# A change to a kernel

A Trainium2 kernel in raw Bass. Each change is traced through the code before it is run; then its result is given, and at the end why.

## The inputs

From the reference program:

~~~python
D_MODEL = 1024
BATCH = 1
SEQ = 256
DEPTH = 4
N_MIXERS = 3
CHUNK = 64
LN_EPS = 1e-5
RMS_EPS = 1e-6
L2_EPS = 1e-6
DN_ALPHA = (2 * DEPTH) ** 0.25
DN_BETA = (8 * DEPTH) ** -0.25
D_FF = ((8 * D_MODEL + 3 * 256 - 1) // (3 * 256)) * 256
GDN_DK = 128
GDN_DV = 128
GDN_HEADS = D_MODEL // GDN_DK
GDN_KEY = GDN_HEADS * GDN_DK
GDN_VAL = GDN_HEADS * GDN_DV
GDN_CONV = 4
GDN_QKV = 2 * GDN_KEY + GDN_VAL
GDN_IN = GDN_QKV + GDN_VAL + 2 * GDN_HEADS
HGRN_DK = 128
HGRN_HEADS = D_MODEL // HGRN_DK
HGRN_DV = D_MODEL // HGRN_HEADS
HGRN_IN = 4 * D_MODEL
GLA_HEADS = 4
GLA_KEY = D_MODEL // 2
GLA_DK = GLA_KEY // GLA_HEADS
GLA_VAL = D_MODEL
GLA_DV = GLA_VAL // GLA_HEADS
GLA_RANK = 16
GLA_TAU = 16.0
GLA_IN = 2 * GLA_KEY + 2 * GLA_VAL + GLA_RANK
N_GDN = (DEPTH + 2) // 3
N_HGRN = (DEPTH + 1) // 3
N_GLA = DEPTH // 3
F32 = jnp.float32
DEPTH_2 = 2
GROUP_WIDTH = D_MODEL // 4
HEAD_DIM = 64
N_HEADS_GROUP = GROUP_WIDTH // HEAD_DIM
D_MIX = 4 * GROUP_WIDTH
MOBA_TOPK = 3
def setup_inputs(seed=0):
    out = dict(first_inputs(seed))
    for name, value in second_inputs(seed + 1).items():
        if name != "x":
            out[name + "_2"] = value
    return out
def setup_inputs(seed=0):
    import zlib
    import numpy as np
    out = dict(_drawn_inputs(seed))
    spreads = {}
    factors = {'gdn_norm_w': 7.412,
     'hgrn_lb_logits': 8.0,
     'hgrn_norm_w': 8.0,
     'gla_b_gk': 6.282,
     'gla_norm_w': 8.0,
     'ssm_conv_b_2': 4.29,
     'ffn_conv_b_2': 3.595}
    for name, (base, spread) in spreads.items():
        noise = np.random.default_rng([zlib.crc32(name.encode()), seed]).standard_normal(out[name].shape)
        drawn = base * np.exp(spread * noise) if base else spread * noise
        out[name] = __import__('jax').numpy.asarray(drawn.astype(out[name].dtype))
    for name, factor in factors.items():
        out[name] = (out[name] * factor).astype(out[name].dtype)
    return out
~~~

## The kernel

This version passes the check below. Parts that the changes do not touch are left out, as marked.

~~~python
from contextlib import ExitStack
import numpy as np
import concourse.bass as bass
from concourse import mybir
F32 = mybir.dt.float32
F32R = mybir.dt.float32r
I32 = mybir.dt.int32
U32 = mybir.dt.uint32
ACT = mybir.ActivationFunctionType
ALU = mybir.AluOpType
AX = mybir.AxisListType
P = 128
T = 256
D = 1024
KT = D // P
# ... lines 16 to 21 left out
HI = 3
EXTRA = HI
SLOT = 2048
HALF = 128
ALL = slice(0, T)
# ... lines 27 to 43 left out
class Signal:
# ... lines 45 to 56 left out
    def tick(self, *key):
        self._value()
        self.n += 1
        loop = self.book.loop
        if key:
            self.book.marks[(self.name,) + key] = (self.n, loop and loop.name)
        return self.sem, 1
    def name_also(self, *key):
        self.book.marks[(self.name,) + key] = (self.n, None)
    def at(self, *key, ago=0):
        n, name = self.book.marks[(self.name,) + key] if self.book.written else \
            self.book.marks.get((self.name,) + key, (1, None))
        if name is not None:
            stride = self.book.strides.get((name, self.name), 0)
            loop = self.book.loop
            if loop is not None and loop.name == name:
                return self.sem, (n - ago * stride) + loop.i * stride
            n += stride * (self.book.strides.get((name, "count"), 1) - 1)
        return self.sem, n
    def now(self):
        return self.sem, self._value()
class Loop:
    def __init__(self, book, eng, name, count):
        self.book, self.eng, self.name, self.count = book, eng, name, count
    def __enter__(self):
        self.signals = []
        self.fori = self.eng.Fori(0, self.count)
# ... lines 84 to 86 left out
    def __exit__(self, *e):
        self.fori.__exit__(*e)
        self.book.loop = None
        self.book.strides[(self.name, "count")] = self.count
        for sig, n in self.signals:
            stride = sig.n - n
            self.book.strides[(self.name, sig.name)] = stride
            sig.n = n + self.count * stride
class Psum:
    def __init__(self, book, banks, sem):
        self.book, self.banks, self.sem = book, banks, sem
        self.next, self.uses, self.where = 0, [0] * 8, {}
    def claim(self, pe, *key, bank=None):
        b = self.next % 8 if bank is None else bank
        self.next += bank is None
        if self.uses[b]:
            pe.wait_ge(*self.book.marks.get(("free", b, self.uses[b]), (self.sem, 1)))
        self.uses[b] += 1
        self.where[key] = b, self.uses[b]
        return self.banks[b]
    def bank(self, *key):
        return self.banks[self.where[key][0]]
    def release(self, signal, *key):
        self.book.marks[("free",) + self.where[key]] = signal.sem, signal.n
N_QK, N_CONV = 8, 12
def units_in(kind):
    if kind == "gdn":
        u = [(4096, 16, "pair8", "ba", 0)]
        u += [(256 * i, 256, "cm", "conv", 2 * i) for i in range(12)]
        u += [(3072 + 256 * i, 256, "cm", "gate", 2 * i) for i in range(4)]
    elif kind == "hgrn":
        u = [(2048, 256, how, "v", 0) for how in ("tok0", "tok1")]
        u += [(2048 + 512, 256, how, "v", 1) for how in ("tok0", "tok1")]
        u += [(1024 + 256 * i, 256, "cm", "f", 2 * i) for i in range(4)]
        u += [(256 * i, 256, "cm", "qsilu", 2 * i) for i in range(4)]
        u += [(3072 + 256 * i, 256, "cm", "gate", 2 * i) for i in range(4)]
    elif kind == "gla":
        u = [(1024, 256, how, "v", 0) for how in ("tok0", "tok1")]
        u += [(1024 + 512, 256, how, "v", 1) for how in ("tok0", "tok1")]
        u += [(3072, 16, "row16", "gk", 0)]
        u += [(256 * i, 256, "cm", "qscaled", 2 * i) for i in range(2)]
        u += [(512 + 256 * i, 256, "cm", "k", 2 * i) for i in range(2)]
        u += [(2048 + 256 * i, 256, "cm", "gate", 2 * i) for i in range(4)]
    else:
        mla, sb, ssm = 768, 1120, 1888
        u = [(512, 256, how, "vv", 0) for how in ("tok0", "tok1")]
        u += [(mla, 192, "cq", "cq", 0), (mla + 192, 160, "ckv", "ckv", 0)]
        u += [(0, 256, "cm", "plain", 0), (256, 256, "cm", "plain", 2)]
        u += [(ssm, 256, "cm", "z", 0)]
        u += [(ssm + 256 + 256 * i, 256, "cm", "xbc", 2 * i) for i in range(2)]
        u += [(ssm + 768, 4, "row4", "dt", 0)]
        u += [(sb, 256, "cm", "plain", 10), (sb + 256, 256, "cm", "plain", 12)]
    return u
PT_LN, PT_CONV, PT_MISC, PT_SSM, PT_FFN = 0, 1, 3, 4, 5
PT_TILES = 9
# ... lines 142 to 145 left out
def build(nc, A, out, book, layers=len(CHAIN)):
    book.restart()
    with ExitStack() as ctx:
# ... lines 149 to 201 left out
        at = mats[:, 8:16, :]
# ... lines 203 to 207 left out
        xh = over("xh", [P, KT, T], "inv")
        xl = over("xl", [P, KT, T], "xn")
# ... lines 210 to 235 left out
        def pj2(i):
            return flat(pj[:, i:i + 2, :])
# ... lines 238 to 265 left out
        def halves(ap, lv, which):
            return ap.rearrange("p h (n two c) -> p h n two c", two=2, c=1 << lv)[:, :, :, which, :]
# ... lines 268 to 282 left out
        pe_unit = signal("pe_unit")
        act_hi, dve_hi, dve_lo, pool_lo = map(signal, ("act_hi", "dve_hi", "dve_lo", "pool_lo"))
        act_proj, dve_conv = map(signal, ("act_proj", "dve_conv"))
# ... lines 286 to 290 left out
        pe_filler = signal("pe_filler")
        psum = Psum(book, banks, out_stored)
        sizes, hi_by, low_share = [], [], []
        def unit_plan(size, engine, share):
# ... lines 295 to 306 stand in the diff
                hi_slot.append(EXTRA if turn and n == 0 else (n - turn) % HI)
            for n in range(3 * F_STEPS):
                unit_plan(SLOT, "act", 8)
                hi_slot.append((1 - turn, EXTRA)[n] if n < 2 else (n - turn) % HI)
            order += range(first, first + n_in + 4)
            f0 = first + n_in + 4
            order += [f0 + 1, f0, *range(f0 + 2, f0 + 3 * F_STEPS)]
        slot_before, last_in, rank = [], {}, {"act": {}, "dve": {}, "low": {}, "pool": {}}
        for n, slot in enumerate(hi_slot):
            slot_before.append(last_in.get(slot))
            last_in[slot] = n
        for n in order:
            for what, of_this in ((hi_by[n], True), ("low", low_share[n] > 0), ("pool", low_share[n] < 8)):
                if of_this:
                    rank[what][n] = len(rank[what]) + 1
        def of_unit(sig, u, i=None):
            return sig.sem, u + 1 if i is None else i * RING + (u + 1)
        def high_part(u):
            return w_extra[:, 0:SLOT] if hi_slot[u] == EXTRA else w_hi[:, hi_slot[u], 0:SLOT]
        def hi_done(u, i=None):
            n = rank[hi_by[u]][u]
            return (act_hi if hi_by[u] == "act" else dve_hi).sem, n if i is None else i * RING + n
        def lo_done(u, i=None):
            return [(sig.sem, rank[what][u] if i is None else i * RING + rank[what][u])
                    for sig, what in ((dve_lo, "low"), (pool_lo, "pool")) if u in rank[what]]
        def loaded(u, i=None):
            n = u // RING + 1
            return w_loaded[u % RING], 32 * n if i is None else (i + n) * 32
        block = ctx.enter_context(nc.Block())
        PARAM_LOADS = []
        def param_rows(tile, row, src, width=P, col=0):
# ... lines 338 to 349 left out
        for half in range(2):
            param_rows(PT_MISC, R_MOBAG, A["moba_qk_g_2"].rearrange("l a c -> (l a) c"), 64, 64 * half)
            d = A["ssm_d_2"].rearrange("l (a b) -> (l a) b", b=2)[:, half:half + 1].rearrange("r (b c) -> r b c", b=1)
            PARAM_LOADS.append((stage[R_SSMD:R_SSMD + 4, PT_MISC * P + 64 * half:PT_MISC * P + 64 * half + 64]
# ... lines 354 to 364 left out
        for dst, col, name in ((head, 0, "gdn_a_log"), (head, 2, "gdn_dt_bias"), (hssm, 0, "ssm_a_log_2"), (hssm, 2, "ssm_dt_bias_2")):
            n = A[name].shape[1]
            for l in range(2):
                IN_LOADS.append((dst[0:n, col + l:col + l + 1], A[name][l:l + 1, :].rearrange("l h -> h l")))
        N_IN = len(IN_LOADS)
# ... lines 370 to 391 stand in the diff
                            wk, xk = w[:, k, c0:c0 + cw], xin[:, k, tokens]
                            m = nc.tensor.matmul(cols, *((wk, xk) if tokens == ALL else (xk, wk)),
                                                 start=(first and step == 0 and k == 0 and (j % 2 == 0)),
                                                 stop=(last and step == 2 and k == tiles - 1), skip_group_check=True)
                return m
            def token_products(u, bank, t, k0, tiles, moving, c=0, width=CHUNK, first=True, last=True, i=None,
                               high_ready=None, low_ready=None, low_last=True, after_high=None, steps=None, before_last=None):
                w_high = high_part(u).rearrange("p (k n) -> p k n", k=tiles)
                w_low = w_lo[:, u % RING, 0:SLOT].rearrange("p (k n) -> p k n", k=tiles)
                x_high, x_low = moving
                rows_of = slice(t * HALF, (t + 1) * HALF)
                pe.wait_ge(*hi_done(u, i))
                orders = [("high", w_high, x_high), ("x low", w_high, x_low), ("w low", w_low, x_high)]
                if steps:
                    orders = [next(o for o in orders if o[0] == what) for what in steps]
                elif low_ready and low_last:
                    orders[1:] = orders[:0:-1]
                for step, (what, w, xin) in enumerate(orders):
                    if step == 1 and after_high:
                        after_high()
                    if step == 2 and before_last:
                        before_last()
                    if what == "w low":
                        for low_part in lo_done(u, i):
                            pe.wait_ge(*low_part)
                    if what == "high" and high_ready:
                        pe.wait_ge(*high_ready)
                    if what == "x low" and low_ready:
                        pe.wait_ge(*low_ready)
# ... lines 421 to 425 left out
            def half_after_norm(u, bank, t, norm, rows_banks=(None, None), left_came=False, before_last=None):
                if not left_came:
                    rows_to_channels(norm, t, 0, rows_banks[0])
                left = token_products(u, bank, t, 0, 4, (xh, xl), first=True, last=False,
                                      high_ready=act_norm.at("x hi", norm, t, 0), low_ready=dve_norm.at("x lo", norm, t, 0),
                                      after_high=lambda: rows_to_channels(norm, t, 1, rows_banks[1]))
                right = token_products(u + 1, bank, t, 4, 4, (xh, xl), first=False, last=True, low_last=False, before_last=before_last,
                                       high_ready=act_norm.at("x hi", norm, t, 1), low_ready=dve_norm.at("x lo", norm, t, 1))
# ... lines 434 to 440 left out
            def pair_after_norm(u, banks_, norm, keys, third):
# ... lines 442 to 445 left out
                for m, key in zip(half_after_norm(u, banks_[1], 1, norm, left_came=True), keys):
                    m.then_inc(*pe_unit.tick(*key))
            def token_pair(u, banks_, keys):
                for kh in range(2):
# ... lines 450 to 452 left out
                    m.then_inc(*pe_unit.tick(*keys[kh]))
# ... lines 454 to 460 left out
            def stay_awake(n, bank=None):
                nonlocal fillers
                fillers += 1
                b = psum.claim(pe, "filler", fillers, bank=psum.next % 8 if bank is None else bank)
# ... lines 465 to 467 left out
                psum.release(pe_filler, "filler", fillers)
            def project(layer, kind, norm):
                nonlocal unit
                psum.next = 4
                for n, (c0, w, how, name, idx) in enumerate(units_in(kind)):
                    if how == "tok0":
                        keys = ("unit", layer, n), ("unit", layer, n + 1)
                        if n == 0:
                            pair = [psum.claim(pe, "proj", layer, n, t) for t in range(2)]
                            second = [psum.claim(pe, "proj", layer, 2, t) for t in range(2)] if kind != "four" else [None]
                            pair_after_norm(unit, pair, norm, keys, second[0])
                        else:
                            token_pair(unit, second, keys)
# ... lines 481 to 486 stand in the diff
                        for t in range(2):
                            for c in range(2):
                                rows_to_channels(norm, t, c)
                        ready = all_rows(norm)
                    b = psum.claim(pe, "proj", layer, n)
                    left, right = b[:, 0:T], b[:, T:2 * T]
                    outs = {"cm": [(left, 0, P, ALL), (right, P, P, ALL)],
                            "pair8": [(b[0:8, 0:T], 0, 8, ALL), (b[0:8, T:2 * T], 8, 8, ALL)],
                            "row16": [(b[0:16, 0:T], 0, 16, ALL)],
                            "row4": [(b[0:4, 0:T], 0, 4, ALL)],
                            "cq": [(left, 0, P, ALL), (b[0:64, T:2 * T], P, 64, ALL)],
                            "ckv": [(left, 0, P, ALL), (b[0:96, T:2 * T], 64, 96, ALL)]}[how]
                    products(unit, outs, KT, w, (xh, xl), **ready).then_inc(*pe_unit.tick("unit", layer, n))
# ... lines 500 to 504 left out
                    if kind == "gla" and n == 6:
# ... lines 506 to 519 left out
            def out_project(layer):
# ... lines 521 to 530 left out
                for c in range(2):
# ... lines 532 to 534 left out
                    m.then_inc(*pe_unit.tick("out", layer, c, 0))
                    unit += 1
                plain = CHAIN[layer][0] != "four"
                for t in range(2):
                    for c in range(2):
# ... lines 540 to 542 left out
                        m.then_inc(*(pe_unit.tick("out", layer, c, 1) if t else pe_norm.tick("out", layer, t, c)))
# ... lines 544 to 546 left out
            def down(layer, hi, lo, key, i, ready, first=False, between=None):
# ... lines 548 to 554 left out
                m.then_inc(*pe_unit.tick("down", layer, key))
                unit += 1
            def last_downs(layer, ready, between=None):
                nonlocal unit
                early = layer >= DEPTH
                def rows_of(n, t, c):
                    return token_products(unit + n, banks[2 * t + c], t, 0, 2, (hid_hi[:, 1 - n], hid_lo[:, 1 - n]), c=c,
                                          first=False, last=(n == 1))
# ... lines 563 to 568 left out
                if early:
                    rows_of(0, 1, 1).then_inc(*pe_unit.tick("down", layer, 9))
# ... lines 571 to 573 left out
                if not early:
                    rows_of(0, 1, 1).then_inc(*pe_unit.tick("down", layer, 9))
                rows_of(1, 1, 0).then_inc(*pe_norm.tick("down", layer, 1, 0))
                rows_of(1, 1, 1).then_inc(*pe_unit.tick("down", layer, "last"))
                unit += 2
            def ffn(layer, norm):
# ... lines 580 to 582 left out
                def gate_up(key, i, freed, between=None):
# ... lines 584 to 589 left out
                    m.then_inc(*pe_unit.tick("gate", layer, key))
# ... lines 591 to 596 left out
                    m.then_inc(*pe_unit.tick("up", layer, key))
                    unit += 1
                def first_gate_up():
# ... lines 600 to 603 left out
                    for m, key in zip(half_after_norm(unit, banks[1], 1, norm, (6, 7), left_came=True), ("gate", "up")):
                        m.then_inc(*pe_unit.tick(key, layer, 0))
                    unit += 2
                def hidden_to_channels(key, ago=0):
                    def run():
                        for t in range(2):
                            pe.wait_ge(*dve_ffn.at("hidden", layer, key, t))
                            for j in range(2):
                                m = nc.tensor.transpose(banks[6][:, j * T + t * HALF:j * T + (t + 1) * HALF],
                                                        hidt[:, t, j * P:(j + 1) * P], ident[:, :])
                        m.then_inc(*pe_ffn.tick("hidden T", layer, key))
# ... lines 615 to 617 left out
                def low(key, ago=0):
# ... lines 619 to 639 left out
            def conv_ffn(layer, norm):
                nonlocal unit
                def gate_up(par_, key, i, freed, parts_ready={}):
                    nonlocal unit
                    for part in range(2):
                        b = banks[4 + 2 * par_ + part]
                        if freed is not None:
                            pe.wait_ge(*freed[part])
                        products(unit, [(b[:, 0:T], 0, P, ALL), (b[:, T:2 * T], P, P, ALL)], KT, T, (xh, xl), i=i,
                                 **(parts_ready if part == 0 else {}))\
                            .then_inc(*pe_unit.tick("gate" if part == 0 else "up", layer, key))
# ... lines 651 to 678 left out
            def params_to_columns():
                pe.wait_ge(param_loaded, 16 * len(PARAM_LOADS))
                for g in range(3):
                    tiles = range(4 * g, min(4 * g + 4, PT_TILES))
# ... lines 683 to 707 left out
            def gdn_values(layer):
                for g in range(4):
                    b = psum.claim(pe, "v", layer, g)
                    pe.wait_ge(*act_proj.at("conv", layer, 11))
# ... lines 712 to 800 left out
            def gdn_correct(layer, lv, g):
# ... lines 802 to 805 left out
                for j in range(4 * g, 4 * g + 4):
                    c = (j % 4) * HALF2
                    if lv == 6:
                        m = nc.tensor.matmul(b[0:HALF2, c:c + HALF2], cx[HALF2:HALF, j, :], inv[HALF2:HALF, 16 + j, HALF2:HALF],
                                             start=True, stop=True)
                        continue
# ... lines 812 to 824 left out
            def gla_gates(layer):
                pe.wait_ge(*act_proj.at("gk", layer))
# ... lines 827 to 831 left out
                                             rows[0:16, 4, :], start=True, stop=True)
                    m.then_inc(*pe_gla.tick("gk", layer, g))
            def gla(layer, kind):
# ... lines 835 to 840 stand in the diff
                    b = psum.claim(pe, "diagonal", layer, g)
                    for j in range(4):
# ... lines 843 to 848 stand in the diff
                        if lv:
                            pe.wait_ge(*dve_gla.at("grown", layer, lv - 1, g))
                        if lv == 7:
# ... lines 852 to 857 left out
                            continue
                        for n in range(heads // 4):
                            b = psum.claim(pe, "level", layer, lv, g, n)
                            for j in range(4):
                                h, t0 = g * heads // 2 + 2 * n + j // 2, (j % 2) * HALF
                                for of_k, of_q in zip(blocks, blocks) if lv < 6 else (blocks,):
                                    m = nc.tensor.matmul(b[of_k, j * P + of_q.start:j * P + of_q.stop],
# ... lines 865 to 870 stand in the diff
                    pe.wait_ge(*dve_gla.at("masked", layer, WHOLE_BLOCKS - 1, g // 2))
                    pe.wait_ge(*act_gla.at("causal", layer, g // 2))
                    for j in (2 * g, 2 * g + 1):
                        h, v0, v1 = j if kind == "hgrn" else j // 2, vb[:, 0, j * P:(j + 1) * P], vb[:, 1, j * P:(j + 1) * P]
# ... lines 875 to 879 left out
                    if g:
                        head_norm(layer, g - 1, act_gla, pe_gla, kind == "gla")
                head_norm(layer, 3, act_gla, pe_gla, kind == "gla")
            def four_ahead(layer, n):
# ... lines 884 to 890 left out
                elif n == 5:
                    mla_products(layer)
                elif n == 6:
                    norm_sums(layer, 0)
                    norm_sums(layer, 1)
                elif n == 7:
# ... lines 897 to 939 left out
            def ssm_rows(layer):
# ... lines 941 to 947 left out
                pe.wait_ge(*act_proj.at("xbc", layer, 1))
# ... lines 949 to 958 left out
            def four(layer):
# ... lines 960 to 963 left out
                def stick_scores(h):
                    b = psum.claim(pe, "z", layer, h)
                    r = slice(64 * (h % 2), 64 * (h % 2) + 64)
                    pe.wait_ge(*act_proj.at("plain", layer, 12))
# ... lines 968 to 1007 left out
                for m in (0, 1, 3, 2):
# ... lines 1009 to 1011 left out
                    for h in range(4):
                        c = m * T + h * 64
                        last = values(b[64 * (h % 2):64 * (h % 2) + 64, (h // 2) * T:(h // 2 + 1) * T],
                                      vb[:, 0, c:c + 64], vb[:, 1, c:c + 64], mats[:, 4 * (m % 2) + h, :])
                    last.then_inc(*pe_four.tick("o", layer, m))
# ... lines 1017 to 1047 left out
        def _(sp):
            unit = 0
            def load(dst, src, i=None):
                nonlocal unit
                if unit >= RING:
                    sp.wait_ge(*of_unit(pe_unit, unit - RING, i))
                half = dst.shape[1] // 2
                for part in (slice(0, half), slice(half, 2 * half)):
                    sp.dma_start(dst[:, part], src[:, part]).then_inc(w_loaded[unit % RING], 16)
# ... lines 1057 to 1079 left out
            for layer, (kind, l) in enumerate(CHAIN[:layers]):
# ... lines 1081 to 1106 left out
                def ffn_load(what, s, i=None):
                    slot = ring[:, unit % RING, :]
                    step = s if i is None else i * 2 + s
# ... lines 1110 to 1146 left out
        def _(pool):
# ... lines 1148 to 1192 left out
            def split(count):
                nonlocal unit
                for _ in range(count):
                    if low_share[unit] < 8:
                        part = slice(sizes[unit] * low_share[unit] // 8, sizes[unit])
                        pool.wait_ge(*hi_done(unit))
                        g.tensor_tensor(w_lo[:, unit % RING, part], ring[:, unit % RING, part], high_part(unit)[:, part], ALU.subtract).then_inc(*pool_lo.tick())
# ... lines 1200 to 1225 left out
        def _(act):
            def run(sig, out_, in_, func, *key, **kw):
                nc.scalar.activation(out_, in_, func, **kw).then_inc(*sig.tick(*key))
            def log_exp_tables():
                nc.scalar.preload_act_table_set("natural_log_exp_and_others")
# ... lines 1231 to 1249 left out
            def rows_high(n, t, c):
                act.wait_ge(*pe_norm.at("xT", n, t, c))
                run(act_norm, xh[:, 4 * c:4 * c + 4, t * HALF:(t + 1) * HALF],
                    psum.bank("xT", n, t, c)[:, :].rearrange("p (k n) -> p k n", k=4), ACT.Copy, "x hi", n, t, c)
            unit = 0
            def cast(count=1, i=None):
                nonlocal unit
                for u in order[unit:unit + count]:
                    if hi_by[u] == "act":
                        n = sizes[u]
                        act.wait_ge(*loaded(u, i))
                        if slot_before[u] is not None:
                            act.wait_ge(*of_unit(pe_unit, slot_before[u], i))
                        nc.scalar.activation(high_part(u)[:, 0:n], ring[:, u % RING, 0:n], ACT.Copy).then_inc(*act_hi.tick())
                unit += count
            def project(layer, kind, l):
                for n, (c0, w, how, name, idx) in enumerate(units_in(kind)):
                    s = act_proj
                    if n + HI < len(units_in(kind)):
                        cast()
                    if how == "tok0":
                        continue
                    if how == "tok1":
                        act.wait_ge(*pe_unit.at("unit", layer, n))
                        for t in range(2):
                            b = psum.bank("proj", layer, n - 1, t)[:, :]
                            if name == "v":
                                run(s, vb[:, t, CHUNK * idx:CHUNK * (idx + 1)], b, ACT.Copy, "v", layer, idx)
                            else:
                                run(s, vb[:, t, :].rearrange("p (a n) -> p a n", a=2)[:, :, 0:T], b.rearrange("p (a n) -> p a n", a=2),
# ... lines 1280 to 1285 stand in the diff
                        four_ahead(layer, l, n)
                        continue
                    if name == "conv":
                        act.wait_ge(*dve_conv.at("conv", layer, idx // 2))
                        run(s, pj2(idx), pj2(idx), ACT.Silu, "conv", layer, idx // 2)
# ... lines 1291 to 1293 left out
                        continue
# ... lines 1295 to 1298 left out
                    if kind == "gdn" and n == N_CONV + 3:
                        act.wait_ge(*s.now())
                        log_exp_tables()
                        qk_rstds(layer, range(6))
                    act.wait_ge(*pe_unit.at("unit", layer, n))
                    if name == "ba":
                        run(s, rows[0:8, 2:4, :].rearrange("p a n -> p (a n)"), b[0:8, :], ACT.Copy, "ba", layer)
                    elif name == "gate" and kind == "gdn" and idx >= 4:
                        run(s, pj2(24 + idx), b[:, :], ACT.Copy, "gate in", layer, idx)
                    elif name == "gate":
                        run(s, pj2(24 + idx), b[:, :], ACT.Silu, "gate", layer, idx)
                    elif name == "f":
                        run(s, pj2(8 + idx), b[:, :], ACT.Copy, "f", layer, idx)
# ... lines 1312 to 1318 left out
                    elif name == "qscaled":
                        run(s, pj2(idx), b[:, :], ACT.Copy, "q", layer, idx, scale=128.0 ** -0.5)
                    elif name == "k":
                        run(s, pj2(4 + idx), b[:, :], ACT.Copy, "k", layer, idx)
                    elif name == "dt":
                        run(s, rows[0:4, 2, :], b[0:4, 0:T], ACT.Copy, "dt", layer)
                    elif name == "plain":
                        run(s, pj2(idx), b[:, :], ACT.Copy, "plain", layer, idx)
                    elif name == "cq":
                        run(s, pj[:, 6, :], b[:, 0:T], ACT.Copy)
                        run(s, pj[0:64, 7, :], b[0:64, T:2 * T], ACT.Copy, "cq", layer)
                    elif name == "ckv":
# ... lines 1331 to 1333 left out
                    elif name == "z":
                        run(s, pj2(16), b[:, :], ACT.Copy, "z in", layer)
                    psum.release(s, *key)
# ... lines 1337 to 1342 left out
                    if kind == "gdn" and n == 0:
                        act.wait_ge(*s.now())
                        decay_rows(layer, l)
# ... lines 1346 to 1353 stand in the diff
                    act.wait_ge(*pe_four.at("n2", layer, r))
                    if r >= 3:
                        act.wait_ge(*(dve_four.at("cn", layer) if r == 3 else dve_four.at("roped in", layer, r - 4)))
# ... lines 1357 to 1359 left out
                if n == 3:
                    act.wait_ge(*act_proj.now())
# ... lines 1362 to 1364 left out
                elif n == 4:
# ... lines 1366 to 1369 left out
                elif n == 5:
                    act.wait_ge(*act_proj.now())
                    for r in range(2):
                        run(s, nsq(r), pj2(2 * r), ACT.Square, "n2", layer, r)
                    mla_copies(layer)
                elif n == 6:
                    n_rstd(0)
                    n_rstd(1)
                elif n == 7:
                    for r in range(2, 6):
                        n_rstd(r)
                elif n == 8:
# ... lines 1382 to 1386 left out
                    act.wait_ge(*act_proj.now())
# ... lines 1388 to 1465 left out
            def ffn(layer):
                def step(par_, key, i=None):
                    cast(1, i)
                    for t in range(2):
                        act.wait_ge(*(pe_ffn.at("half", layer, key) if t == 0 else pe_unit.at("up", layer, key)))
# ... lines 1471 to 1493 left out
            def conv_ffn(layer):
                nonlocal unit
                def gated(par_, key, before, i=None):
                    cast(2, i)
                    act.wait_ge(*dve_ffn.at("conv gate", layer, key))
# ... lines 1499 to 1555 left out
            def gdn(layer, l):
# ... lines 1557 to 1577 left out
                def first(g):
# ... lines 1579 to 1601 left out
                for what, t in (("u0", 0), ("u1", 1)):
                    for g in range(2):
                        act.wait_ge(*pe_gdn.at(what, layer, g))
# ... lines 1605 to 1609 left out
            def gla_decays(layer, kind):
# ... lines 1611 to 1626 left out
                act.wait_ge(*(act_proj.at("f", layer, 6) if kind == "hgrn" else s.now()))
# ... lines 1628 to 1633 left out
                if kind == "hgrn":
# ... lines 1635 to 1642 left out
            def block_copies(layer, heads):
                s, hg = act_gla, heads // 2
                for lv in range(WHOLE_BLOCKS, 7):
                    c = 1 << lv
                    for g in range(2):
                        act.wait_ge(*dve_gla.at("masked", layer, WHOLE_BLOCKS - 1, g))
                        for n in range(hg // 2):
# ... lines 1650 to 1655 left out
                            psum.release(s, "level", layer, lv, g, n)
                for g in range(2):
                    act.wait_ge(*pe_gla.at("level", layer, 7, g))
                    run(s, across[:, g * hg:(g + 1) * hg, :],
# ... lines 1660 to 1665 stand in the diff
                    head_norms(layer, act_gla, pe_gla, dve_gla, False, 1.0 / 128 ** 2, bias=const[:, C_QSCALE:C_QSCALE + 1])
                else:
                    head_norms(layer, act_gla, pe_gla, dve_gla, True, 1.0 / 256)
            def four(layer, l):
# ... lines 1670 to 1673 left out
                for n in range(8 + 4):
                    if n < 8:
# ... lines 1676 to 1682 left out
                        psum.release(s, "score", layer, n)
# ... lines 1684 to 1744 left out
        def _(dve):
# ... lines 1746 to 1772 left out
            def split(count=1, i=None):
                nonlocal unit
                for u in order[unit:unit + count]:
                    n, share = sizes[u], sizes[u] * low_share[u] // 8
                    w, high = ring[:, u % RING, :], high_part(u)
                    if hi_by[u] == "dve":
                        dve.wait_ge(*loaded(u, i))
                        if slot_before[u] is not None:
                            dve.wait_ge(*of_unit(pe_unit, slot_before[u], i))
                        v.tensor_copy(high[:, 0:n], w[:, 0:n]).then_inc(*dve_hi.tick())
                    dve.wait_ge(*hi_done(u, i))
                    v.tensor_tensor(w_lo[:, u % RING, 0:share], w[:, 0:share], high[:, 0:share], ALU.subtract).then_inc(*dve_lo.tick())
                unit += count
            def hidden_parts(par_, *key):
                high, low, src = flat(hid_hi[:, par_]), flat(hid_lo[:, par_]), flat(hid[:, par_])
# ... lines 1788 to 1802 left out
            def angles(j):
                s = dve_setup
                turn = sq[:, 0:4, :]
# ... lines 1806 to 1827 left out
            def project(layer, kind, l):
                for n, (c0, w, how, name, idx) in enumerate(units_in(kind)):
# ... lines 1830 to 1849 left out
                    base, tiles, n_tiles = (0, (PT_CONV + l) * P, 24) if name == "conv" else \
# ... lines 1851 to 1853 left out
                    dve.wait_ge(*pe_unit.at("unit", layer, n))
# ... lines 1855 to 1860 left out
            def four_ahead(layer, l, n):
# ... lines 1862 to 1900 left out
                elif n == 9:
                    dve.wait_ge(*act_proj.at("dt", layer))
# ... lines 1903 to 1937 left out
            def residual(n, key, scale, t, c):
                if key[0] == "out":
                    dve.wait_ge(*(pe_norm.at("out", key[1], t, c) if t == 0 else pe_unit.at("out", key[1], c, 1)))
                    where = "out", key[1], t, c
                else:
                    dve.wait_ge(*(pe_norm.at("down", key[1], t, c) if (t, c) != (1, 1) else pe_unit.at("down", key[1], "last")))
                    where = "ffn", key[1], 2 * t + c
# ... lines 1945 to 1962 left out
            def layer_norm(n, key, next_kind):
# ... lines 1964 to 2007 left out
                last = n + 1 if to_rms else n
# ... lines 2009 to 2032 left out
            def ffn(layer, l):
# ... lines 2034 to 2036 left out
                def step(par_, key, i, f0):
# ... lines 2038 to 2047 left out
                    for part, what in enumerate(("gate", "up")):
# ... lines 2049 to 2051 left out
                        dve.wait_ge(*pe_unit.at(what, layer, key))
# ... lines 2053 to 2085 left out
            def head_norms(layer, sig, act_sig, pe_sig, both, w_col, w_step):
                dve.wait_ge(*(sig.at("gate", layer) if sig is dve_gdn else act_proj.at("gate", layer, 6)))
# ... lines 2088 to 2107 left out
            def decay_rows(layer, l):
                s = dve_gdn
                dve.wait_ge(*act_proj.at("ba", layer))
# ... lines 2111 to 2146 left out
            def gdn(layer, l):
# ... lines 2148 to 2192 left out
                def last_gates():
                    dve.wait_ge(*act_gdn.at("gate sigma", layer))
# ... lines 2195 to 2208 left out
            def gla(layer, kind, l):
# ... lines 2210 to 2219 left out
                if kind == "hgrn":
# ... lines 2221 to 2246 left out
                    dve.wait_ge(*act_proj.at("f", layer, 6))
# ... lines 2248 to 2269 left out
                dve.wait_ge(*act_proj.at("q", layer, 6 if kind == "hgrn" else 2))
                tt(s, flat(qd)[:, 0:n], flat(q), ratio[:, 0:n], ALU.mult, "q decayed", layer)
                due(len(units_in(kind)))
                hg = heads // 2
                def diagonal():
                    m = ident[:, :].rearrange("p (a n) -> p a n", a=1).to_broadcast([P, 4, P])
                    for g in range(hg):
# ... lines 2277 to 2279 left out
                        psum.release(s, "diagonal", layer, g)
                def grown(lv, g):
# ... lines 2282 to 2286 left out
                    for x, by, which in ((kg, wk, 0), (qg, wq, 1)):
                        x = halves(x, lv, which)
                        tt(s, x, x, by.rearrange("p h (n a) -> p h n a", a=1).to_broadcast(list(x.shape)), ALU.mult, "grown", layer, lv, g)
                def masked(lv, g):
                    c = 1 << lv
                    m = halves(level[:, lv:lv + 1, :].bitcast(U32), lv, 1).to_broadcast([P, 4, HALF2 // c, c])
                    for n in range(hg // 2):
                        h0 = g * hg + 2 * n
                        to = own[:, h0:h0 + 2, :, :].rearrange("p h t n -> p (h t) n")
# ... lines 2296 to 2302 stand in the diff
                        dve.wait_ge(*pe_gla.at("level", layer, lv, g, hg // 2 - 1))
                        if lv:
                            dve.wait_ge(*s.at("masked" if lv <= WHOLE_BLOCKS else "grown", layer, lv - 1, g))
# ... lines 2306 to 2311 left out
                head_norms(layer, s, act_gla, pe_gla, kind == "gla", PT_MISC * P + (R_HGRN if kind == "hgrn" else R_GLA),
                           kind == "gla")
            def four(layer, l):
                s = dve_four
                def stick(h):
# ... lines 2317 to 2319 left out
                    psum.release(s, "z", layer, h)
                def ssm_weights(g):
# ... lines 2322 to 2325 left out
                    psum.release(s, "bc", layer, g)
# ... lines 2327 to 2363 left out
                dve.wait_ge(*act_proj.at("z", layer))
# ... lines 2365 to 2437 left out
~~~

## The check

Each version is built for the chip and then run in the instruction-level simulator with its race detector on. The run must end, and the outputs must be finite and agree with the reference within bounds. A version can fail by a data race, a semaphore race, a deadlock, NaN or inf, wrong values, a read of memory that it has not written, or a refusal by the build. The simulator fills memory that was never written with NaN and refuses most reads of bytes that still belong to an earlier tile. The race detector takes semaphore waits and drains, with what follows from them, as order. Queue order serves between TensorE's matmuls and transposes, except in the row-tile case below; on another engine it does not order a compute instruction's write after an earlier compute instruction's read, whatever the distance. It also counts as data races, when nothing orders them, two engines on one PSUM bank and 32-partition quadrant, reads included; two matmuls from different row tiles of one tiling mode into one bank and quadrant; and two Pool instructions in which different Q7 cores both read or both write the same 16 partitions, the cores being counted from each operand's start partition. A wait on an engine's compute instruction covers its earlier compute instructions. Most reads of SBUF or PSUM bytes last written under another tensor's name are refused, padding included.

## Change 1, to the kernel above

~~~diff
--- before.py
+++ after.py
@@ -295,12 +295,14 @@
             sizes.append(size)
             hi_by.append(engine)
             low_share.append(share)
+        def late_gates(kind):
+            return kind in ("hgrn", "gla")
         order, hi_slot, turn = [], [], 0
         for layer, (kind, _) in enumerate(CHAIN[:layers]):
             n_in, first = len(units_in(kind)), len(sizes)
             for n, (_, w, *_) in enumerate(units_in(kind)):
                 unit_plan(KT * w, "act" if n < HI or kind == "four" else "dve", 2 if n >= (HI if layer else RING - 1) and kind == "gdn" else 8)
-                hi_slot.append((n - 1 - turn) % HI if n else EXTRA)
+                hi_slot.append(EXTRA if n == 0 or late_gates(kind) and n == n_in - 1 else (n - 1 - turn) % HI)
             turn = kind != "four"
             for n in range(4):
                 unit_plan(SLOT, "act" if turn and n == 0 else "dve", 8)
@@ -370,22 +372,28 @@
         @block.tensor
         def _(pe):
             unit = fillers = 0
-            def products(u, outs, tiles, width, moving, first=True, last=True, i=None, high_ready=None, low_ready=None):
+            def products(u, outs, tiles, width, moving, first=True, last=True, i=None, high_ready=None, low_ready=None,
+                         part=range(10 ** 6)):
                 n = tiles * width
                 w_high = high_part(u)[:, 0:n].rearrange("p (k n) -> p k n", k=tiles)
                 w_low = w_lo[:, u % RING, 0:n].rearrange("p (k n) -> p k n", k=tiles)
                 x_high, x_low = moving
-                pe.wait_ge(*hi_done(u, i))
+                if 0 in part:
+                    pe.wait_ge(*hi_done(u, i))
                 orders = [("high", w_high, x_high), ("w low", w_low, x_high), ("x low", w_high, x_low)]
                 if not high_ready:
                     orders[1:] = orders[:0:-1]
+                count = 0
                 for step, (what, w, xin) in enumerate(orders):
-                    if what == "w low":
+                    if what == "w low" and count in part:
                         for low_part in lo_done(u, i):
                             pe.wait_ge(*low_part)
                     ready = high_ready if what == "high" else low_ready if what == "x low" else None
                     for j, (cols, c0, cw, tokens) in enumerate(outs):
                         for k in range(tiles):
+                            count += 1
+                            if count - 1 not in part:
+                                continue
                             if ready and j == 0:
                                 for what_ready in ready(k):
                                     pe.wait_ge(*what_ready)
@@ -481,6 +489,8 @@
                         unit += 2
                         continue
                     if how == "tok1":
+                        continue
+                    if late_gates(kind) and n >= len(units_in(kind)) - 2:
                         continue
                     ready = {}
                     if n == 0:
@@ -835,6 +845,17 @@
                 heads = 8 if kind == "hgrn" else 4
                 q = pj[:, 0:heads, :]
                 k = yb_t[:, 0:8, :] if kind == "hgrn" else pj[:, 4:8, :]
+                n_in = len(units_in(kind))
+                def gate_part(which, part):
+                    nonlocal unit
+                    if 0 in part:
+                        psum.claim(pe, "proj", layer, n_in - 2 + which)
+                    b = psum.bank("proj", layer, n_in - 2 + which)
+                    m = products(unit, [(b[:, 0:T], 0, P, ALL), (b[:, T:2 * T], P, P, ALL)], KT, T, (xh, xl), part=part)
+                    if 6 * KT - 1 in part:
+                        m.then_inc(*pe_unit.tick("unit", layer, n_in - 2 + which))
+                        unit += 1
+                gate_part(0, range(0, 24 if kind == "hgrn" else 28))
                 pe.wait_ge(*act_proj.at("q", layer, 6 if kind == "hgrn" else 2))
                 pe.wait_ge(*act_gla.at("k", layer))
                 for g in range(heads // 2):
@@ -843,6 +864,8 @@
                         h, t = 2 * g + j // 2, slice((j % 2) * HALF, (j % 2 + 1) * HALF)
                         m = nc.tensor.matmul(b[:, j * P:(j + 1) * P], k[:, h, t], q[:, h, t], start=True, stop=True)
                     m.then_inc(*pe_gla.tick("diagonal", layer, g))
+                if kind == "hgrn":
+                    gate_part(0, range(24, 48))
                 pe.wait_ge(*dve_gla.at("q decayed", layer))
                 for lv in range(8):
                     for g in range(2):
@@ -865,6 +888,13 @@
                                                          k[:, h, t0 + of_k.start:t0 + of_k.stop],
                                                          qd[:, h, t0 + of_q.start:t0 + of_q.stop], start=True, stop=True)
                             m.then_inc(*pe_gla.tick("level", layer, lv, g, n))
+                        step = 2 * lv + g
+                        if kind == "hgrn" and step < 8:
+                            gate_part(1, range(6 * step, 6 * step + 6))
+                        if kind == "gla" and step < 2:
+                            gate_part(0, range(28 + 10 * step, 38 + 10 * step))
+                        elif kind == "gla" and step < 8:
+                            gate_part(1, range(8 * (step - 2), 8 * (step - 2) + 8))
                 psum.next = 4
                 for g in range(4):
                     b = psum.claim(pe, "o", layer, g)
@@ -1280,6 +1310,8 @@
                                     ACT.Copy, "vv", layer, idx)
                             psum.release(s, "proj", layer, n - 1, t)
                         continue
+                    if late_gates(kind) and n >= len(units_in(kind)) - 2:
+                        continue
                     key = ("proj", layer, n)
                     b = psum.bank(*key)
                     if name == "xbc":
@@ -1346,8 +1378,6 @@
                     if kind in ("hgrn", "gla") and (name, idx) in (("f", 6), ("k", 2)):
                         gla_decays(layer, kind)
                 act.wait_ge(*act_proj.now())
-                if kind in ("hgrn", "gla"):
-                    log_exp_tables()
             def four_ahead(layer, l, n):
                 s = act_four
                 def n_rstd(r):
@@ -1660,6 +1690,14 @@
                         psum.bank("level", layer, 7, g)[:, 0:hg * P].rearrange("p (h n) -> p h n", h=hg), ACT.Copy, "causal", layer, g)
                     psum.release(s, "level", layer, 7, g)
             def gla(layer, kind, l):
+                n_in = len(units_in(kind))
+                for n in (n_in - 2, n_in - 1):
+                    act.wait_ge(*pe_unit.at("unit", layer, n))
+                    run(act_proj, pj2(24 + units_in(kind)[n][4]), psum.bank("proj", layer, n)[:, :], ACT.Silu,
+                        "gate", layer, units_in(kind)[n][4])
+                    psum.release(act_proj, "proj", layer, n)
+                act.wait_ge(*act_proj.now())
+                log_exp_tables()
                 cast()
                 block_copies(layer, 8 if kind == "hgrn" else 4)
                 if kind == "hgrn":
@@ -2296,7 +2334,7 @@
                         scores = psum.bank("level", layer, lv, g, n)[:, :].rearrange("p (a n) -> p a n", a=4)
                         v.copy_predicated(halves(to, lv, 1), m, halves(scores, lv, 1)).then_inc(*s.tick("masked", layer, lv, g))
                         psum.release(s, "level", layer, lv, g, n)
-                dve.wait_ge(*pe_unit.at("unit", layer, len(units_in(kind)) - 1))
+                dve.wait_ge(*pe_unit.at("unit", layer, len(units_in(kind)) - 3))
                 diagonal()
                 for lv in range(7):
                     for g in range(2):
~~~

### Trace

1. Hunks in order.
- Plan: `late_gates` is true for hgrn and gla. The last input unit of those kinds moves to the `EXTRA` high slot.
- `products`: a `part` range selects which matmuls of a unit are issued. The waits for the high and low weights become conditional.
- PE `project`: the last two units (gates, idx 4 and 6) are skipped for late kinds.
- PE `gla`: `gate_part(which, part)` claims a bank at part 0 and ticks `pe_unit` at matmul 47. Its pieces are placed before the diagonal, after it, and between level steps.
- ACT `project`: skips those two units and drops `log_exp_tables()` at its end.
- ACT `gla`: first copies both gates with Silu into `pj2(24 + idx)`, releases their banks, then loads the tables.
- DVE `gla`: the wait before `diagonal()` goes from unit n_in-1 to unit n_in-3.

2. Unit counts. For hgrn, `units_in` gives 2+2+4+4+4 = 16, so gates 14 and 15 are late. For gla it gives 4+1+2+2+4 = 13, so 11 and 12 are late. `products` issues 3 steps x 2 outs x KT = 8, that is 48 matmuls. `if 6 * KT - 1 in part` tests 47.
- hgrn gate 0: ranges 0-23 and 24-47, complete. hgrn gate 1: `range(6 * step, 6 * step + 6)` for steps 0 to 7, the last being 42-47, complete.
- gla gate 0: 0-27, 28-37, 38-47, complete. gla gate 1: `8 * (step - 2)` for steps 2 to 7, the last 40-47, complete.
- The counts close. `unit` rises once per gate, so gate 1 is addressed only after gate 0 has ticked.

3. Do split products lose a weight wait? `if 0 in part: pe.wait_ge(*hi_done(u, i))` stands before the first piece. With `high_ready` None the orders are high, x low, w low, and `count` reaches 32 on entry to w low. For hgrn gate 0 the second piece covers 24-47, so `count in part` holds at 32. For hgrn gate 1 the piece must contain 32: step 5 covers 30-35, and it does. For gla gate 0, 28-37 contains 32. For gla gate 1, step 6 covers 32-39. Each low wait is issued before the first w low matmul; later ones follow on the same queue.

4. Accumulation. Each out has its own 256-column half of one bank, and `start` is set only at step 0, k 0, j 0. The second half then finds its bits clear and overwrites, as the Trainium skill says under the four PSUM rules. Matmuls of other groups run between the pieces. They would have to enter the same bank to disturb the bits, and the claims decide that; step 6 follows them.

5. High slots. For an hgrn layer after a layer with `turn` 1, unit 14 takes (14-1-1)%3 = 0 and unit 15 takes `EXTRA`, last used by unit 0. The output units take EXTRA, 0, 1, 2. Output unit 0 is cast by ACT in `cast()`, after the gate copies have waited for unit 15, so its `slot_before` wait is already met. Output unit 1 waits for unit 14 on DVE. Where DVE splits it depends on `due`, whose body is left out; no finding rests on it.

6. Bank rotation for hgrn, with real numbers. `project` sets `psum.next = 4`. The first pair and `second` take 4, 5, 6, 7; units 4 to 13 take ten more, so next = 18 if no other call claims by rotation in between. Then in PE `gla`:
- gate 0: claim 18, bank 2.
- `for g in range(heads // 2)`: four diagonals, claims 19-22, banks 3, 4, 5, 6. Gate 0 is then finished by `range(24, 48)`.
- step 0 (lv 0, g 0): `for n in range(heads // 4)` makes two claims, 23 and 24, banks 7 and 0.
- `gate_part(1, range(0, 6))`: claim 25, bank 1.
- step 1: 26, 27, banks 2, 3. step 2: 28, 29, banks 4, 5. step 3: 30, 31, banks 6, 7.
- step 4 (lv 2, g 0): 32, 33, banks 0 and 1.
Claim 33 reaches bank 1, held by gate 1. The absolute numbers do not matter: the eighth rotating claim after gate 1's own returns to its bank, and steps 1 to 4 make exactly eight.

7. Is gate 1's bank released by then? `claim` runs `pe.wait_ge(*self.book.marks.get(("free", b, self.uses[b]), ...))` before raising the use count, so the wait is for the release of gate 1's use. Once the book is written, that mark is the one from ACT `gla`: `psum.release(act_proj, "proj", layer, n)` with n = 15. The `act_proj` value it names comes from the Silu copy of unit 15, which follows `act.wait_ge(*pe_unit.at("unit", layer, n))`. That tick is issued only where 47 is in `part`, after step 7 (lv 3, g 1). At step 4 the PE has issued matmuls 0-23 of gate 1; 24-47 stand behind the blocked claim on the same queue. PE waits for ACT's release, and ACT waits for the PE's tick.

8. Could an unseen line change the rotation? The level loop is printed from `for lv in range(8)` through `m.then_inc(...)` and the new pieces, except for lines under `if lv == 7:`. The printed `psum.next = 4` is after the loop. The claims give no `bank=`. The lv 7 branch is not reached by step 4. Nothing printed breaks the cycle. Hgrn does occur: `N_HGRN = (DEPTH + 1) // 3` is 1.

9. Gate 0 of hgrn: bank 2 returns at step 1, claim 26. Unit 14 ticked after the diagonals, and ACT copies it before waiting for unit 15, so that claim can be granted. Banks 3 to 6 come back from DVE through `psum.release(s, "diagonal", layer, g)`, whose preceding wait is now only for unit 13. The moved wait therefore avoids an earlier cycle but does not touch gate 1's bank.

10. Gla, same test. Heads are 4, so there are two diagonals and one claim per level step. Gate 0 sees two diagonals and two level claims before matmul 47. Gate 1 is claimed after step 2 and finished after step 7, with five claims between. Neither reaches eight, so gla has no such cycle.

11. Remaining places. The new Silu copy reads PSUM on ACT and writes `pj2(28)` or `pj2(30)`, legal operands. The shortened DVE wait could expose `xh` and `xl`, which are laid over `inv` and `xn`, if `own` or the grown tiles share those bytes; their declarations are left out, so this stays open. `gla_decays` now has no `log_exp_tables()` between it and `gla`; its body is left out too.

12. Weighing. The certain fault is the hgrn wait cycle at lv 2, g 0: PE needs gate 1's bank freed, while the freeing copy needs gate 1's remaining 24 matmuls. It holds on every schedule, because both queues are in order. The possible race of step 11 rests on unseen aliases and ranks below it. The forecast is a deadlock in the hgrn layer.

Verdict before the run: it deadlocks (chance of passing: 4 in 100).

### Result

The version deadlocked.

~~~text
DeadlockException: Deadlock detected!
simulate(): machine quiescent with 54 timeline(s) still parked — deadlock:
  core 0 I-13457: parked on SemWait { wait: SyncWait { sync_type: semaphore, id: 117, ant_name: Some("pe_unit"), wait_mode: sem_ge_imm, wait_value: Some(70), wait_reg: None }, receive_overhead_ns: 0 }
  core 0 I-14645: parked on SemWait { wait: SyncWait { sync_type: semaphore, id: 119, ant_name: Some("dve_hi"), wait_mode: sem_ge_imm, wait_value: Some(47), wait_reg: None }, receive_overhead_ns: 35 }
  core 0 I-15238: parked on SemWait { wait: SyncWait { sync_type: semaphore, id: 117, ant_name: Some("pe_unit"), wait_mode: sem_ge_imm, wait_value: Some(70), wait_reg: None }, receive_overhead_ns: 8 }
[cut]
~~~

## Trying a fix

Steps 6 and 7 found this cycle. The two `pe_unit` waits for 70 name hgrn unit 15: 54 units of layer 0 plus 16, assuming gdn leads `CHAIN`. The PE entry is cut. Gate 1 must finish before step 4's second claim; denser pieces keep it among the levels.

~~~diff
--- before.py
+++ after.py
@@ -890,6 +890,6 @@
                             m.then_inc(*pe_gla.tick("level", layer, lv, g, n))
                         step = 2 * lv + g
-                        if kind == "hgrn" and step < 8:
-                            gate_part(1, range(6 * step, 6 * step + 6))
+                        if kind == "hgrn" and step < 4:
+                            gate_part(1, range(12 * step, 12 * step + 12))
                         if kind == "gla" and step < 2:
                             gate_part(0, range(28 + 10 * step, 38 + 10 * step))
~~~

Four pieces of 12 cover matmuls 0 to 47; the third contains 32, so the low wait stays. Unit 15 ticks after step 3, with six claims behind its own, and the eighth follows ACT's release. Gla needs no change. The risk is hidden: a DVE split of output unit 0 inside the early levels would wait for ACT's cast, and the shortened DVE wait may expose a race on `xh` or `xl`. Passing is likelier than not. Chance of passing: 66 in 100.

The patched version passed the check.

The pass confirms that finishing gate 1 by step 3 removes the cycle, and that neither risk in the forecast, a DVE split too early or a race on `xh` or `xl`, shows in the simulator; the patched version was not run on a chip. The patch cures the fault. It gives up the gate matmuls between level steps 4 to 7 of hgrn. The pieces for `kind == "gla"` stay as they were. The try assumed the unprinted start of `CHAIN`.

## Why change 1 failed

The rule comes from `claim`: the eighth rotating claim after an open bank's own waits for that bank's release, so the accumulation must be complete by then. Before the change, `project` issued all 48 matmuls of a gate and its tick before the next claim. A chip would hang as well: the Trainium skill's page on debugging hangs lists unsatisfiable semaphore waits as a cause. This is not run.

The trace in hindsight. The forecast was right, and steps 6 and 7 decided it. Step 6's absolute numbers assume no other rotating claim in `project`, as it says, and the cycle does not need them. Step 8 checks the printed loop for anything that would break the count, and step 10's count for gla holds. Step 11's doubts about `xh` and `xl` aliases and about the tables rested on left-out lines. The patched version keeps the shortened DVE wait and the later `log_exp_tables()` and passed, which settles the doubt about `xh` and `xl` for the simulator, not for the chip.

To carry over. When an accumulation is split so that its PSUM bank stays open across other rotating claims, count the claims between its first and last matmul. With eight banks taken in plain rotation, the eighth later rotating claim waits for the open bank itself.
